# A change to a kernel

A Trainium2 kernel in raw Bass. Each change is traced through the code before it is run; then its result is given, and at the end why.

## The inputs

From the reference program:

~~~python
D_MODEL = 1024
BATCH = 1
SEQ = 256
DEPTH = 2
EPS = 1e-6
ROPE_THETA = 10000.0
D_FF = 2816
CONV_K = 4
BLOCK = 128
D_MIX = 2 * D_MODEL
SSD_WIDTH = D_MIX // 2
SSD_HEAD_DIM = 64
SSD_HEADS = SSD_WIDTH // SSD_HEAD_DIM
SSD_GROUPS = 2
SSD_STATE = 128
SSD_CONV_DIM = SSD_WIDTH + 2 * SSD_GROUPS * SSD_STATE
SSD_CHUNK = 128
ML_WIDTH = D_MIX - SSD_WIDTH
ML_HEADS = 4
ML_V_DIM = ML_WIDTH // ML_HEADS
ML_QK_DIM = ML_V_DIM // 2
ML_CHUNK = 128
HY_SPLITS = (SSD_WIDTH, SSD_CONV_DIM, SSD_HEADS, ML_HEADS * ML_QK_DIM, ML_HEADS * ML_QK_DIM,
             ML_WIDTH, ML_WIDTH, ML_HEADS, ML_HEADS)
HY_IN = sum(HY_SPLITS)
ATT_HEAD_DIM = 64
ATT_HEADS = D_MODEL // ATT_HEAD_DIM
IDX_HEADS = ATT_HEADS // 2
IDX_DIM = ATT_HEAD_DIM
TOPK_MAX = 256
SA_SPLITS = (ATT_HEADS * ATT_HEAD_DIM, ATT_HEAD_DIM, ATT_HEAD_DIM, IDX_HEADS * IDX_DIM, IDX_DIM, IDX_HEADS)
SA_IN = sum(SA_SPLITS)
N_EVEN = (DEPTH + 1) // 2
N_ODD = DEPTH // 2
GRID_W = 64
NA_HEADS = 8
NA_HEAD_DIM = 64
def setup_inputs(seed=0):
    out = dict(first_inputs(seed))
    for name, value in second_inputs(seed + 1).items():
        if name != "x":
            out[name + "_2"] = value
    return out
def setup_inputs(seed=0):
    import zlib
    import numpy as np
    out = dict(_drawn_inputs(seed))
    spreads = {}
    factors = {'hy_conv_b': 2.89,
     'hy_d_skip': 3.611,
     'hy_igate_bias': 64.0,
     'hy_mlstm_norm': 3.438,
     'sa_q_norm': 8.0,
     'sa_k_norm': 8.0,
     'na_q_norm_2': 8.0,
     'na_k_norm_2': 8.0,
     'na_rpb_2': 5.971,
     'gla_gf_up_2': 2.669,
     'gla_gf_bias_2': 22.546,
     'gla_gb_bias_2': 43.04,
     'gla_out_norm_2': 3.886,
     'mla_cq_norm_2': 8.0,
     'mla_ckv_norm_2': 8.0,
     'mla_q_norm_2': 8.0,
     'mla_k_norm_2': 8.0,
     'ffn2_norm_2': 2.696,
     'gla_gb_up_2': 8.0}
    for name, (base, spread) in spreads.items():
        noise = np.random.default_rng([zlib.crc32(name.encode()), seed]).standard_normal(out[name].shape)
        drawn = base * np.exp(spread * noise) if base else spread * noise
        out[name] = __import__('jax').numpy.asarray(drawn.astype(out[name].dtype))
    for name, factor in factors.items():
        out[name] = (out[name] * factor).astype(out[name].dtype)
    return out
~~~

## The kernel

This version passes the check below. Parts that the changes do not touch are left out, as marked.

~~~python
from contextlib import ExitStack
import concourse.bass as bass
import numpy as np
from concourse import mybir
F32 = mybir.dt.float32
F32R = mybir.dt.float32r
BF16 = mybir.dt.bfloat16
I32 = mybir.dt.int32
ALU = mybir.AluOpType
ACT = mybir.ActivationFunctionType
AX = mybir.AxisListType
P = 128
S = 256
TT = S // P
D = 1024
KD = D // P
FF = 2816
# ... lines 18 to 21 left out
SLOTS = 4
LEAD = 3
SLOT = 2048
COLS = 256
CHUNKS = FF // COLS
FF_K = FF // P
DOWN_KS = ((0, 8), (8, 16), (16, FF_K))
# ... lines 29 to 51 left out
SA_TILES = (4, 5, 6, 0, 1, 2, 3)
SA_W = [min(COLS, SA_IN - i * COLS) for i in SA_TILES]
# ... lines 54 to 77 left out
C_ID, C_CAUS_T, C_INV = 0, 128, 256
# ... lines 79 to 83 left out
FFN_PIECES = [SLOT] * FFN_UP + [COLS * (k1 - k0) for _ in range(4) for k0, k1 in DOWN_KS]
MIXER_PIECES = [[SLOT] * (6 + 4 + 12 + 8), [KD * w for w in SA_W] + [SLOT] * 4]
MIXER_PIECES += [[(k1 - k0) * 2 * Z_HALF for k0, k1 in Z_FIRST_KS] + [SLOT] * 2 + [2 * MLA_H * MLA_QK] + [SLOT] * 11
                 + [SLOT] * (3 * (4 + 2) + 4)] * 2
STAGES = 3 * len(MIXER_PIECES)
# ... lines 89 to 132 left out
        self.see, self.banks, self.piece = Tally(), Banks(), 0
# ... lines 134 to 139 left out
def two_blocks(nc, A, out):
    with ExitStack() as ctx:
# ... lines 142 to 145 left out
        xT = sb("xT", [P, KD, S])
        hT = sb("hT", [P, 2, KD, S], F32R)
        with ExitStack() as m:
            raw = sb("raw", [P, SLOTS, SLOT], where=m)
        part_lo = sb("part_lo", [P, SLOTS, SLOT], F32R)
        part_hi = sb("part_hi", [P, SLOTS, SLOT], F32R)
# ... lines 152 to 181 left out
        x_tok = squares[:, :].rearrange("p (a d) -> p a d", a=TT)
        gdec = sb("gdec", [P, 2, 2, 4])
        heads4 = sb("heads4", [ML_H, 1])
        acc = ctx.enter_context(nc.psum_tensor("acc", [P, 4, 512], F32))
        bank = ctx.enter_context(nc.psum_tensor("bank", [P, 4, 512], F32))
# ... lines 187 to 194 left out
        with ExitStack() as m:
            ff = sb("ff", [P, 2, FF_K, S], F32R, where=m)
# ... lines 197 to 288 left out
        raw_in = [sem(f"raw_in{i}") for i in range(SLOTS)]
# ... lines 290 to 293 left out
        piece_done = sem("piece_done")
# ... lines 295 to 318 left out
        out_done = sem("out_done")
# ... lines 320 to 322 left out
        down_low, down_added, first_full, first_ready = (
            sem("down_low_rows"), sem("down_added"), sem("last_pair_first_full"), sem("last_pair_first_ready"))
        out_full = sem("out_full")
        acc_full, acc_taken = sem("acc_full"), sem("acc_taken")
        x_ready, hT_hi, hT_ready = sem("x_ready"), sem("hT_hi"), sem("hT_ready")
# ... lines 328 to 339 left out
        x_token = sem("x_token")
# ... lines 341 to 346 left out
        steps = {n: sem(f"{n}_step") for n in ("pe", "act", "dve", "pool", "sp")}
        ident = const[:, C_ID:C_ID + P]
# ... lines 349 to 376 left out
        def load(t, src):
# ... lines 378 to 381 left out
            dst = raw[:, n % SLOTS, 0:k * src.shape[2]].rearrange("p (k c) -> p k c", k=k)
            t.e.dma_start(dst, src).then_inc(raw_in[n % SLOTS], 16)
# ... lines 384 to 391 left out
        def split_hi(t, n):
            if n < len(PIECES):
                size = PIECES[n]
                t.e.wait_ge(raw_in[n % SLOTS], 16 * (n // SLOTS + 1))
                t.e.activation(part_hi[:, n % SLOTS, 0:size], raw[:, n % SLOTS, 0:size], ACT.Copy).then_inc(hi_ready, 1)
        def split_lo(t, n):
            if n < len(PIECES):
                size = PIECES[n]
                t.e.wait_ge(hi_ready, n + 1)
                t.e.tensor_tensor(part_lo[:, n % SLOTS, 0:size], raw[:, n % SLOTS, 0:size],
                                  part_hi[:, n % SLOTS, 0:size].bitcast(F32), ALU.subtract).then_inc(lo_ready, 1)
# ... lines 403 to 408 left out
        def through(t):
            return SLOTS + t.piece
        def arrived(t):
# ... lines 412 to 414 left out
            return n % SLOTS
        def slot_cols(s, part, w=COLS):
            return parts[part][:, s, 0:KD * w].rearrange("p (k c) -> p k c", k=KD)
# ... lines 418 to 435 left out
        def ffn_sync(t, wg, wu, wd):
# ... lines 437 to 447 left out
            for b in range(4):
                for k0, k1 in DOWN_KS:
                    load(t, down[:, k0:k1, b * COLS:(b + 1) * COLS])
        def up_banks(c, which):
            return (acc if c % 2 else bank)[:, 2 * which:2 * which + 2, :]
        def high_of(banks):
            return banks[:, :, 0:S]
        def low_of(banks):
            return banks[:, :, S:2 * S]
        def down_banks(b):
# ... lines 458 to 473 stand in the diff
            def narrow(f, ks):
                for k in ks:
                    if f == 0:
                        hi_k(k)
                    pe.matmul(up_banks(0, 0)[:, f, 0:S], slot_cols(s, 1)[:, k, f * P:(f + 1) * P], hT[:, 0, k, :],
                              start=(k == 0), stop=False, skip_group_check=True)
            def both(f, ks):
                for k in ks:
                    if f == 0:
                        both_k(k)
                    mm = pe.matmul(up_banks(0, 0)[:, f, :].rearrange("p (h s) -> p h s", h=2),
                                   slot_cols(s, 0)[:, k, f * P:(f + 1) * P], hT[:, :, k, :], start=False,
                                   stop=(k == KD - 1), skip_group_check=True)
                return mm
            for f in range(2):
                narrow(f, range(0, KD - 2))
                both(f, range(0, KD - 2))
            for k in (KD - 2, KD - 1):
                for f in range(2):
                    narrow(f, (k,))
# ... lines 494 to 496 left out
        def ffn_up_opening(t, hi_k, both_k):
            pe = t.e
            for g in range(2):
                ks = range(g * KD // 2, (g + 1) * KD // 2)
# ... lines 501 to 504 left out
                for f in range(2):
                    for k in ks:
                        if f == 0:
                            hi_k(k)
                        pe.matmul(up_banks(0, 0)[:, f, 0:S], slot_cols(0, 1)[:, k, f * P:(f + 1) * P], hT[:, 0, k, :],
                                  start=(k == 0), stop=False, skip_group_check=True)
                for k in ks:
                    both_k(k)
                    for f in range(2):
                        mm = pe.matmul(up_banks(0, 0)[:, f, :].rearrange("p (h s) -> p h s", h=2),
                                       slot_cols(0, 0)[:, k, f * P:(f + 1) * P], hT[:, :, k, :], start=False,
                                       stop=(k == KD - 1), skip_group_check=True)
            mm.then_inc(piece_done, 1)
        def down_tile(pe, rows_hl, moving, d, first, last, passes=PASSES):
            for g, w in passes:
                mm = pe.matmul(acc[:, d // 2, (d % 2) * S:(d % 2 + 1) * S], rows_hl(w)[:, d * P:(d + 1) * P], moving(g),
# ... lines 521 to 538 stand in the diff
            all_taken(t)
            if k == 0:
                ffn_up_opening(t, *hT_waits(t))
            else:
                ffn_up_first(t, arrived(t), *hT_waits(t))
            ffn_up(t, 0, arrived(t), 1, between=lambda: root_col_tensor(t, acc[:, 3, :]))
            done = CHUNKS * k
            for c in range(1, CHUNKS):
                for which in range(2):
                    s = arrived(t)
                    if c == 1 and which == 0:
                        pe.wait_ge(acc_taken, 4 * t.acc_uses)
                    if c == 1 and which == 1:
# ... lines 552 to 555 left out
                    if c > 1:
                        pe.wait_ge(up_out if which else gate_out, done + c - 1)
                    if c == 2 and which == 1:
                        pe.wait_ge(root_row_ready, t.roots)
                    ffn_up(t, c, s, which)
            last_of_acc, last_of_bank = done + CHUNKS - 1, done + CHUNKS
            room = ((gate_out, last_of_acc), (gate_out, last_of_bank), (up_out, last_of_bank), (up_out, last_of_acc))
            for b in range(4):
                for j, (k0, k1) in enumerate(DOWN_KS):
                    s = arrived(t)
                    if j == 0:
                        pe.wait_ge(*room[b])
# ... lines 568 to 584 stand in the diff
            for c in range(CHUNKS):
                n = CHUNKS * k + c
                v = silu_gate[:, c % 2, :]
                act.wait_ge(piece_done, SLOTS + p + 2 * c + 1)
                if c:
                    act.wait_ge(gate_out, n)
                else:
                    act.wait_ge(sums_ready, 3 * (k // 2) + 2 * (k % 2) + 1)
                act.activation(low_rows[:, 0, :, :], low_of(up_banks(c, 0)), ACT.Copy).then_inc(gate_low, 1)
# ... lines 594 to 597 left out
                act.wait_ge(piece_done, SLOTS + p + 2 * c + 2)
                if c:
                    act.wait_ge(up_out, n)
                act.activation(low_rows[:, 1, :, :], low_of(up_banks(c, 1)), ACT.Copy).then_inc(up_low, 1)
# ... lines 602 to 612 left out
                act.activation(ff[:, 0, 2 * c:2 * c + 2, :], v.rearrange("p (f s) -> p f s", f=2), ACT.Copy)\
# ... lines 614 to 616 left out
        def ffn_down_scalar(t, at):
            act = t.e
            def high(k):
                act.activation(hT[:, 0, k, :], xT[:, k, :], ACT.Copy, scale=gain[:, at + k:at + k + 1]).then_inc(hT_hi, 1)
            def low_out(f0, f1):
                act.activation(down_rows[:, f0:f1, :], low_of(down_banks(b))[:, f0:f1, :], ACT.Copy).then_inc(down_low, 1)
            for b in range(4):
                next_hi(t)
                next_hi(t)
                if at is None and b:
                    x_out_scalar(t, b - 1)
                if b < 3:
                    act.wait_ge(piece_done, SLOTS + t.piece + 1)
                    low_out(0, 2)
                    next_hi(t)
                    act.wait_ge(x_ready, t.see(x_ready))
                    if at is not None:
# ... lines 634 to 646 stand in the diff
                if at is not None:
                    act.activation(square_rows[:, b, :, :], xT[:, 2 * b:2 * b + 2, :], ACT.Square).then_inc(x_squares, 1)
            next_hi(t)
# ... lines 650 to 658 stand in the diff
            for c in range(CHUNKS):
                n = CHUNKS * k + c
                v = silu_gate[:, c % 2, :].rearrange("p (f s) -> p f s", f=2)
                dve.wait_ge(piece_done, SLOTS + p + 2 * c + 1)
                dve.wait_ge(gate_low, n + 1)
                dve.tensor_tensor(v, high_of(up_banks(c, 0)), low_rows[:, 0, :, :], ALU.add).then_inc(gate_out, 1)
                if c == 0:
                    next_lo(t)
# ... lines 667 to 671 left out
                dve.wait_ge(piece_done, SLOTS + p + 2 * c + 2)
                dve.wait_ge(up_low, n + 1)
                dve.tensor_tensor(up_rows, high_of(up_banks(c, 1)), low_rows[:, 1, :, :], ALU.add).then_inc(up_out, 1)
# ... lines 675 to 687 left out
                dve.tensor_tensor(ff[:, 1, 2 * c:2 * c + 2, :], v, ff[:, 0, 2 * c:2 * c + 2, :].bitcast(F32), ALU.subtract)\
                    .then_inc(gated_ready, 1)
                if c == 1 and k == 0:
                    setup_vector(t)
        def ffn_down_vector(t, at):
            dve = t.e
            def added(k0, k1, sig):
                v, f0, f1 = xT[:, k0:k1, :], k0 % 2, k0 % 2 + k1 - k0
                dve.wait_ge(down_low, t.see(down_low))
                dve.scalar_tensor_tensor(v, high_of(down_banks(b))[:, f0:f1, :], 0.5, v, ALU.mult, ALU.add)\
                    .then_inc(down_added, 1)
# ... lines 699 to 704 stand in the diff
                                         hT[:, 0, k, :].bitcast(F32), ALU.mult, ALU.subtract).then_inc(hT_ready, 1)
            for b in range(4):
                next_lo(t)
                next_lo(t)
                if b < 3:
                    dve.wait_ge(piece_done, SLOTS + t.piece + 1)
                    added(2 * b, 2 * b + 2, x_ready)
                    next_lo(t)
                    if at is not None:
                        low(2 * b)
# ... lines 715 to 725 stand in the diff
                    dve.wait_ge(x_squares, t.see(x_squares))
                    if b:
                        t.link(dve.tensor_tensor(square_rows[:, 0, :, :], square_rows[:, 0, :, :], square_rows[:, b, :, :],
                                                 ALU.add))
            if at is not None:
                dve.tensor_tensor(sums[:, :], squares[:, 0:S], squares[:, S:2 * S], ALU.add).then_inc(sums_ready, 1)
            next_lo(t)
        def acc_is_free(t):
# ... lines 734 to 745 left out
        def root_row_tensor(t, out):
            pe = t.e
            pe.wait_ge(root_col_ready, t.see(root_col_ready))
            for a in range(TT):
                mm = pe.matmul(out[:, a * P:(a + 1) * P], root_col[:, a:a + 1].to_broadcast([P, P]), ident,
# ... lines 751 to 753 left out
        def pre_scalar(t, at):
            act = t.e
            for b in range(4):
                act.wait_ge(x_ready, t.see(x_ready))
                for k in (2 * b, 2 * b + 1):
                    act.activation(hT[:, 0, k, :], xT[:, k, :], ACT.Copy, scale=gain[:, at + k:at + k + 1])\
                        .then_inc(hT_hi, 1)
            act.activation(squares[:, :], xT[:, :, :].rearrange("p k s -> p (k s)"), ACT.Square).then_inc(x_squares, 1)
# ... lines 762 to 768 left out
        def acc_filled(t, b, all_told=False):
            if b < 3 or all_told:
                t.e.wait_ge(acc_full, t.see(acc_full))
            else:
                t.e.wait_ge(piece_done, SLOTS + t.piece + 2)
        def add_vector(t, b, scale):
            dve = t.e
            acc_filled(t, b, scale is None)
            v = xT[:, 2 * b:2 * b + 2, :]
# ... lines 778 to 781 left out
            ins.then_inc(x_ready, 1)
            dve.wait_ge(x_ready, t.see(x_ready))
            dve.sem_inc(acc_taken, 1)
            t.see(acc_taken)
        def pre_vector(t, at, scale):
# ... lines 787 to 789 left out
            def low(b):
                dve.wait_ge(hT_hi, t.see(hT_hi, 2))
                for k in (2 * b, 2 * b + 1):
                    dve.scalar_tensor_tensor(hT[:, 1, k, :], xT[:, k, :], gain[:, at + k:at + k + 1],
                                             hT[:, 0, k, :].bitcast(F32), ALU.mult, ALU.subtract).then_inc(hT_ready, 1)
# ... lines 795 to 868 left out
        def flip_tensor(t, src, n, rows_out=P, order=None):
            pe, out = t.e, []
            pe.wait_ge(flip_src, t.see(flip_src))
            for k0 in range(0, n, 2):
                b = claim(t)
                out.append((taken[b], t.banks.uses[b]))
                for k in range(k0, min(k0 + 2, n)):
                    for a in range(TT):
                        o = (k - k0) * S + a * P
                        mm = pe.transpose(bank[0:rows_out, b, o:o + P], src(k, a), ident if order is None else order)
                mm.then_inc(full[b], 1)
            return out
        def flip_out(t, dst, n, scale, rows_out, mine):
            for k0 in range(0, n, 2):
# ... lines 883 to 886 left out
                ks = range(k0, min(k0 + 2, n))
                if not callable(scale):
                    parts = [(dst[0:rows_out, k0:k0 + len(ks), :],
                              bank[0:rows_out, b, 0:len(ks) * S].rearrange("p (k s) -> p k s", s=S), scale)]
                else:
                    parts = [(dst[0:rows_out, k, :], bank[0:rows_out, b, (k - k0) * S:(k - k0 + 1) * S], scale(k))
                             for k in ks]
# ... lines 894 to 939 left out
        def project_tensor(t, widths, feature_major=False, h_waits=None, root=False):
            pe = t.e
            for i, w in enumerate(widths):
                s = arrived(t)
                b = claim(t, by_piece=True)
                def product(a, k, p, q, first, last, both=False):
                    if feature_major:
                        return pe.matmul(bank[:, b, a * S:(a + 1) * S], slot_cols(s, q)[:, k, a * P:(a + 1) * P],
                                         hT[:, p, k, :], start=first, stop=last)
                    return pe.matmul(bank[:, b, a * COLS:a * COLS + w], hT[:, p, k, a * P:(a + 1) * P],
                                     slot_cols(s, q, w)[:, k, :], start=first, stop=last, skip_group_check=both)
                if h_waits:
                    for ks in (range(KD - 1), range(KD - 1, KD)):
                        for a in range(2):
                            for k in ks:
# ... lines 955 to 958 left out
                            for k in ks:
# ... lines 960 to 982 left out
        def pair_tensor(t, pair, g, s=None, parts=range(TT)):
# ... lines 984 to 986 left out
            for a in parts:
                for k in range(4):
                    for p, q in PASSES:
                        mm = pe.matmul(bank_of(pair[a]), hT[:, p, 4 * g + k, a * P:(a + 1) * P],
# ... lines 991 to 996 left out
        def pair_scalar(t, pair, dst, done, func=ACT.Copy, scale=root_col):
            for a in range(TT):
                if a == 0:
                    t.e.wait_ge(full[pair[0]], t.banks.filled[pair[0]])
                else:
                    t.e.wait_ge(piece_done, SLOTS + done)
# ... lines 1003 to 1070 left out
        def out_piece(t, actT, k0, first=False, last=False):
            pe = t.e
            s = arrived(t)
            for d in range(KD):
                for k in (k0, k0 + 1):
                    mm = down_tile(pe, lambda w: slot_rows(s, w)[:, k - k0, :], lambda g: actT[:, g, k, :], d,
                                   first and k == k0, last and k != k0)
# ... lines 1078 to 1080 left out
        def hybrid_tensor(t):
# ... lines 1082 to 1087 left out
            def gates(ks, passes):
                for k in ks:
                    for p, q in passes:
                        (low_k if q else hi_k)(k)
                        mm = pe.matmul(bank[0:GATES, b, 0:S], w_gates_s[:, p, k, :], hT[:, q, k, :],
# ... lines 1093 to 1109 left out
            for h in range(2):
                pe.wait_ge(hy_xs, h + 1)
                for c in range(TT):
                    b = claim(t)
                    for k in range(4):
                        mm = pe.transpose(bank[:, b, k * P:(k + 1) * P], conv[:, 4 * h + k, c * P:(c + 1) * P], ident)
                    mm.then_inc(full[b], 1)
            b = claim(t)
            for g in range(SSD_G):
                mm = pe.transpose(bank[:, b, g * P:(g + 1) * P], conv[:, 8 + g, 0:P], ident)
# ... lines 1120 to 1131 left out
            def spread(n, h):
                b = claim(t)
                for j in range(2):
                    pe.matmul(bank[:, b, j * S:(j + 1) * S], picks[:, h + j:h + j + 1].to_broadcast([P, P]),
                              split_rows[:, n, :], start=(j == 0), stop=False, skip_group_check=True)
                pe.matmul(bank_of(b).rearrange("p (k n) -> p k n", k=4), hy_ident[:, :], masks, start=False, stop=True,
                          skip_group_check=True).then_inc(full[b], 1)
# ... lines 1139 to 1192 left out
            for h in range(ML_H):
                mm = pe.transpose(bank[:, b, h * P:(h + 1) * P], mk[:, h, 0:P], ident)
# ... lines 1195 to 1240 left out
            def flip(src, made, ks=range(0, 8, 2)):
                written = []
                for k0 in ks:
                    made(k0)
                    b = claim(t)
                    for k in (k0, k0 + 1):
                        for a in range(TT):
                            o = (k - k0) * S + a * P
                            mm = pe.transpose(bank[:, b, o:o + P], src(k, a), ident)
# ... lines 1250 to 1257 left out
            for k0 in range(0, 8, 2):
                pe.wait_ge(*y_made[k0 // 2])
                out_piece(t, yT, k0, first=(k0 == 0))
# ... lines 1261 to 1263 left out
            for k0 in range(0, 8, 2):
                pe.wait_ge(*h_made[k0 // 2])
                out_piece(t, hT, k0, last=(k0 == 6))
        def hybrid_scalar(t):
# ... lines 1268 to 1293 left out
            def v_out(dst):
                b = t.banks.take(by_piece=True)
                act.wait_ge(piece_done, SLOTS + t.piece + 1)
# ... lines 1297 to 1407 left out
        def hybrid_vector(t):
# ... lines 1409 to 1423 left out
            def xbc_out(i, b, piece):
                dve.wait_ge(piece_done, SLOTS + piece)
# ... lines 1426 to 1437 left out
            first = []
# ... lines 1439 to 1563 left out
            k1 = qk_bank()
# ... lines 1565 to 1831 left out
        def sparse_scalar(t):
            act = t.e
            tiles = [sa[:, :, i * COLS:i * COLS + w] for i, w in zip(SA_TILES, SA_W)]
# ... lines 1835 to 1837 left out
            def out_of(j, b=None):
# ... lines 1839 to 1841 left out
                act.wait_ge(piece_done, SLOTS + n0 + j + 1)
# ... lines 1843 to 1863 left out
            first = out_of(3)
# ... lines 1865 to 1867 left out
            act.wait_ge(*first)
# ... lines 1869 to 1877 left out
            squares_of(tiles[4], 4).then_inc(squares_ready, 1)
# ... lines 1879 to 1893 left out
            squares_of(tiles[5], 0).then_inc(sa_late_squares, 1)
# ... lines 1895 to 1914 left out
            for j in range(1, SA_H // 2 + 2):
# ... lines 1916 to 1919 left out
                if j == 1:
                    act.wait_ge(*last)
                    squares_of(tiles[6], 4).then_inc(sa_late_squares, 1)
# ... lines 1923 to 1925 left out
                if j > 1:
                    act.wait_ge(sa_value, j - 1)
                    act.activation(hT[:, 0, j - 2, :], bank[:, value_bank, 0:S], ACT.Copy).then_inc(sa_out_hi, 1)
# ... lines 1929 to 1942 left out
        def sparse_vector(t):
# ... lines 1944 to 1997 left out
            first = head_views(sa, 0, 8)
# ... lines 1999 to 2135 left out
        def branch_tensor(t, k0, second_half=None):
# ... lines 2137 to 2201 left out
        def na_tensor(t, l, pair):
# ... lines 2203 to 2234 left out
            for i in range(NA_H + 3):
# ... lines 2236 to 2246 left out
                if i >= 4 and i % 2 == 0:
# ... lines 2248 to 2251 left out
                    for st in range(TT):
                        for h in (h0, h0 + 1):
                            r = lo(h)
                            mm = pe.matmul(acc[r:r + 64, 3, 0:S], z[:, st, Z_NV + h * 64:Z_NV + (h + 1) * 64],
                                           soft_pT[:, h % 2, st * S:(st + 1) * S], start=(st == 0), stop=(st == TT - 1),
                                           skip_group_check=True)
# ... lines 2258 to 2385 left out
        def gla_tensor(t, l):
# ... lines 2387 to 2416 left out
            for parity in range(2):
                b = claim(t)
                r = 64 * parity
                for j in range(2):
                    h = 2 * j + parity
                    for a in range(TT):
                        o = (j * TT + a) * P
                        pe.matmul(bank[:, b, o:o + P], a_in[:, h, a, :], z[:, a, Z_GV + h * P:Z_GV + (h + 1) * P],
                                  start=True, stop=False, skip_group_check=True)
                        for d, c in (((0, 1), (1, 0), (1, 1)), ((0, 2), (0, 3), (1, 2)))[a]:
                            n = c - 1 if d == 0 else 2 - c
                            mm = pe.matmul(bank[64 * (c % 2):64 * (c % 2) + 64, b, o:o + P],
                                           ep[r:r + 64, d, j, c * 64:(c + 1) * 64], gst[r:r + 64, d, j, n, :],
                                           start=False, stop=False, skip_group_check=True)
# ... lines 2431 to 2462 left out
        def gla_vector(t, l):
# ... lines 2464 to 2466 left out
            for d in range(2):
# ... lines 2468 to 2470 left out
                for n in range(3):
                    c = n if d == 0 else 3 - n
                    for j in range(2):
                        o = (2 * j + n // 2) * P
                        added = bank[:, of_half[c % 2], o:o + P]
                        if n == 0:
                            ins = dve.tensor_copy(gst[:, d, j, 0, :], added)
                        else:
                            ins = dve.scalar_tensor_tensor(gst[:, d, j, n, :], gst[:, d, j, n - 1, :],
                                                           gdec[:, d, j, c:c + 1], added, ALU.mult, ALU.add)
# ... lines 2481 to 2515 left out
        def mla_tensor(t, l, go_made):
# ... lines 2517 to 2530 left out
            for i in range(MLA_H + 3):
                if i < MLA_H and i % 2 == 0:
                    pair = []
                    for h in (i, i + 1):
                        b = claim(t)
                        pair.append(b)
                        for a in range(TT):
                            pe.matmul(bank[:, b, a * S:(a + 1) * S], lqT[:, h, a * P:(a + 1) * P], lkT[:, h, :],
                                      start=(a == 0), stop=False, skip_group_check=True)
                    for a in range(TT):
                        for h, b in zip((i, i + 1), pair):
                            r = 64 * (h % 2)
                            mm = pe.matmul(bank[:, b, a * S:(a + 1) * S], lqrT[r:r + 64, h // 2, a * P:(a + 1) * P],
                                           lkrT[r:r + 64, h // 2, :], start=False, stop=True, skip_group_check=True)
# ... lines 2545 to 2548 left out
                if 0 <= h < MLA_H:
                    pe.wait_ge(mla_norm, MLA_H * l + h + 1)
                    b = claim(t)
                    for st in range(TT):
                        for a in range(TT):
                            o = st * S + a * P
                            mm = pe.transpose(bank[:, b, o:o + P], soft[:, h % 3, a, st * P:(st + 1) * P], ident)
# ... lines 2556 to 2570 left out
        def mla_scalar(t, l):
            act = t.e
            pair = None
            def fill(i):
# ... lines 2575 to 2579 left out
                elif i < 5:
# ... lines 2581 to 2654 left out
        def triple_tensor(t, l):
# ... lines 2656 to 2659 left out
            first = [claim(t, by_piece=(j == 3)) for j in range(4)]
            for n, (k0, k1) in enumerate(Z_FIRST_KS):
                s = arrived(t)
                for j, b in enumerate(first):
                    a, c = j // 2, j % 2 * Z_HALF
                    for k in range(k0, k1):
                        for p, q in PASSES:
                            if j == 0:
                                (low_k if p else hi_k)(k)
                            mm = pe.matmul(bank[:, b, 0:Z_HALF], hT[:, p, k, a * P:(a + 1) * P],
                                           slot_part(s, q, k1 - k0, 2 * Z_HALF)[:, k - k0, c:c + Z_HALF],
                                           start=(k == 0 and p + q == 0), stop=(k == KD - 1 and p == 1))
                    if k1 == KD and j < 3:
# ... lines 2673 to 2679 left out
            for b in first:
# ... lines 2681 to 2684 left out
            for d in range(2):
                for a in range(TT):
                    mm = pe.transpose(acc[0:16, 1, d * S + a * P:d * S + (a + 1) * P],
                                      z[:, a, Z_GL + 16 * d:Z_GL + 16 * d + 16], ident)
# ... lines 2689 to 2697 left out
            for i, n in enumerate((3, 4)):
# ... lines 2699 to 2736 left out
            def flip_mix(half):
                pe.wait_ge(mix_ready, t.see(mix_ready))
                for k0 in (4 * half, 4 * half + 2):
                    b = claim(t)
                    for k in (k0, k0 + 1):
                        for a in range(TT):
                            mm = pe.transpose(bank[:, b, (k - k0) * S + a * P:(k - k0) * S + (a + 1) * P],
                                              mix[:, a, k * P:(k + 1) * P], ident)
                    mm.then_inc(full[b], 1)
                    banks.append(evicted(t, b))
            def out_tile(s, d, k, passes=PASSES):
                return down_tile(pe, lambda w: slot_rows(s, w)[:, k % 2, :], lambda g: hT[:, g, k, :], d, k == 0,
# ... lines 2749 to 2778 left out
        def triple_scalar(t, l):
            act = t.e
            first = [t.banks.take(by_piece=(j == 3)) for j in range(4)]
# ... lines 2782 to 2784 left out
            for j, b in enumerate(first):
# ... lines 2786 to 2788 left out
                else:
                    act.wait_ge(piece_done, SLOTS + t.piece + 1)
                act.activation(z[:, a, o:o + Z_HALF], bank[:, b, 0:Z_HALF], ACT.Copy, scale=root_col[:, a:a + 1])\
                    .then_inc(taken[b], 1)
            for b in first:
# ... lines 2794 to 2812 left out
            for i, n in enumerate((3, 4)):
# ... lines 2814 to 2873 left out
            for k0 in range(0, KD, 2):
# ... lines 2875 to 2877 left out
                act.activation(hT[:, 0, k0:k0 + 2, :], halves(b), ACT.Copy, scale=0.5).then_inc(mix_hi, 1)
# ... lines 2879 to 2882 left out
        def triple_vector(t, l):
# ... lines 2884 to 2908 left out
            for at, table in zip((R_MQ, R_MK), tables):
                lo, hi = (rows[:, at + P + n:at + P + n + 32].unsqueeze(1).to_broadcast([P, TT, 32]) for n in (0, 32))
                for n, (c, g) in enumerate(((cos, lo), (sin, hi), (sin, lo), (cos, hi))):
# ... lines 2912 to 2936 left out
            def turn(lo, hi, table, out_lo, out_hi, tmp):
                for n, v in enumerate((lo, hi, lo, hi)):
# ... lines 2939 to 2989 left out
            for k0 in range(0, KD, 2):
# ... lines 2991 to 2995 left out
                dve.scalar_tensor_tensor(hT[:, 1, k0:k0 + 2, :], halves(b), 0.5, hT[:, 0, k0:k0 + 2, :].bitcast(F32),
# ... lines 2997 to 3019 left out
        def setup_vector(t):
# ... lines 3021 to 3024 left out
            dve.tensor_copy(hy_ident[:, :], ident)
# ... lines 3026 to 3045 left out
        block = ctx.enter_context(nc.Block())
        @block.sync
        def _(sp):
            t = Thread(sp, steps["sp"])
            for half in range(2):
                c = slice(half * 512, (half + 1) * 512)
                sp.dma_start(x_tok[:, :, c], A["x"][0].rearrange("(a p) d -> p a d", p=P)[:, :, c]).then_inc(x_in[half], 16)
            for n in range(4):
# ... lines 3054 to 3064 stand in the diff
            smalls.append((dst, src))
        at = 0
        for name in ("ffn_norm", "mix_norm", "ffn1_norm_2", "mix_norm_2", "ffn2_norm_2"):
            v = A[name].rearrange("l i (k p) -> (l i k) p", p=P) if len(A[name].shape) == 3 else \
                A[name].rearrange("l (k p) -> (l k) p", p=P)
            small(gain_rows[at:at + v.shape[0], 0, :], v)
            at += v.shape[0]
        at = 0
# ... lines 3073 to 3101 left out
        def _(act):
            t = Thread(act, steps["act"])
            act.dma_start(ident, A["constants"][:, 0:P]).then_inc(ident_in, 16)
# ... lines 3105 to 3108 left out
            for b in range(4):
                act.wait_ge(x_ready, t.see(x_ready))
                for k in (2 * b, 2 * b + 1):
                    act.activation(hT[:, 0, k, :], xT[:, k, :], ACT.Copy, scale=gain[:, k:k + 1]).then_inc(hT_hi, 1)
# ... lines 3113 to 3115 left out
            act.activation(squares[:, :], xT[:, :, :].rearrange("p k s -> p (k s)"), ACT.Square).then_inc(x_squares, 1)
# ... lines 3117 to 3125 left out
        def _(pool):
# ... lines 3127 to 3134 left out
            pool.wait_ge(piece_done, SLOTS + len(FFN_PIECES) + len(MIXER_PIECES[0]) - 7)
# ... lines 3136 to 3138 left out
            def layer_rows(l):
                for d, v in enumerate((A["gla_gf_bias_2"], A["gla_gb_bias_2"])):
# ... lines 3141 to 3143 left out
                for d, v in enumerate((A["gla_gf_up_2"], A["gla_gb_up_2"])):
# ... lines 3145 to 3147 left out
            def pieces_through(n):
                return SLOTS + sum(len(FFN_PIECES) + len(m) for m in MIXER_PIECES[:n + 1]) + n * len(FFN_PIECES)
# ... lines 3150 to 3186 left out
        def _(dve):
# ... lines 3188 to 3199 left out
            def low_part(k):
                if k % 2 == 0:
                    dve.wait_ge(hT_hi, t.see(hT_hi, 2))
                dve.scalar_tensor_tensor(hT[:, 1, k, :], xT[:, k, :], gain[:, k:k + 1], hT[:, 0, k, :].bitcast(F32),
# ... lines 3204 to 3229 left out
        def _(pe):
            t = Thread(pe, steps["pe"])
            t.acc_uses = t.roots = 0
            pe.sem_inc(piece_done, SLOTS)
            pe.wait_ge(setup_v, 1)
            pe.wait_ge(ident_in, 16)
            for c in range(4):
# ... lines 3237 to 3243 left out
                for k in (2 * c, 2 * c + 1):
                    for a in range(TT):
                        mm = pe.transpose(acc[:, c, (k % 2) * S + a * P:(k % 2) * S + (a + 1) * P],
                                          x_tok[:, a, k * P:(k + 1) * P], ident)
# ... lines 3248 to 3276 left out
~~~

## The check

Each version is built for the chip and then run in the instruction-level simulator with its race detector on. The run must end, and the outputs must be finite and agree with the reference within bounds. A version can fail by a data race, a semaphore race, a deadlock, NaN or inf, wrong values, a read of memory that it has not written, or a refusal by the build. The simulator fills memory that was never written with NaN and refuses most reads of bytes that still belong to an earlier tile.

## Change 1, to the kernel above

~~~diff
--- before.py
+++ after.py
@@ -458,16 +458,29 @@
             return (acc, bank, bank, acc)[b][:, (0, 0, 2, 2)[b]:(2, 2, 4, 4)[b], :]
         def ffn_up(t, c, s, which, between=None):
             pe = t.e
-            for f in range(2):
-                b = up_banks(c, which)[:, f, :]
-                for k in range(KD):
-                    pe.matmul(b.rearrange("p (h s) -> p h s", h=2), slot_cols(s, 0)[:, k, f * P:(f + 1) * P],
-                              hT[:, :, k, :], start=(k == 0), stop=False, skip_group_check=True)
-                for k in range(KD):
-                    mm = pe.matmul(b[:, 0:S], slot_cols(s, 1)[:, k, f * P:(f + 1) * P], hT[:, 0, k, :],
-                                   start=False, stop=(k == KD - 1), skip_group_check=True)
-                if between and f == 0:
+            tiles = up_banks(c, which)
+            narrow_first = which == 0
+            def wide(first):
+                for f in range(2):
+                    for k in range(KD):
+                        mm = pe.matmul(tiles[:, f, :].rearrange("p (h s) -> p h s", h=2),
+                                       slot_cols(s, 0)[:, k, f * P:(f + 1) * P], hT[:, :, k, :], start=(first and k == 0),
+                                       stop=(not first and k == KD - 1), skip_group_check=True)
+                return mm
+            def narrow(first):
+                for f in range(2):
+                    for k in range(KD):
+                        mm = pe.matmul(tiles[:, f, 0:S], slot_cols(s, 1)[:, k, f * P:(f + 1) * P], hT[:, 0, k, :],
+                                       start=(first and k == 0), stop=(not first and k == KD - 1), skip_group_check=True)
+                return mm
+            if narrow_first:
+                narrow(True)
+                mm = wide(False)
+            else:
+                wide(True)
+                if between:
                     between()
+                mm = narrow(False)
             mm.then_inc(piece_done, 1)
         def ffn_up_first(t, s, hi_k, both_k):
             pe = t.e
@@ -521,18 +534,36 @@
                                start=(first and d % 2 == 0 and g + w == 0), stop=(last and g == 1),
                                skip_group_check=True)
             return mm
-        def ffn_down(t, k, b, s, ks, on_first=None):
+        def ffn_down(t, b, s, k0, k1, split_end):
             pe = t.e
-            for f in range(2):
-                out = down_banks(b)[:, f, :]
-                for i in ks:
-                    pe.matmul(out.rearrange("p (h s) -> p h s", h=2), slot_cols(s, 0)[:, i - ks.start, f * P:(f + 1) * P],
-                              ff[:, :, i, :], start=(i == 0), stop=False, skip_group_check=True)
-                for i in ks:
-                    mm = pe.matmul(out[:, 0:S], slot_cols(s, 1)[:, i - ks.start, f * P:(f + 1) * P], ff[:, 0, i, :],
-                                   start=False, stop=(i == FF_K - 1), skip_group_check=True)
-                if on_first and f == 0:
-                    on_first(mm)
+            tiles = down_banks(b)
+            narrow_first = (3 * b + k0 // 8) % 2 == 0
+            def wide(f, first):
+                for k in range(k0, k1):
+                    mm = pe.matmul(tiles[:, f, :].rearrange("p (h s) -> p h s", h=2),
+                                   slot_cols(s, 0)[:, k - k0, f * P:(f + 1) * P], ff[:, :, k, :], start=(first and k == 0),
+                                   stop=(not first and k == FF_K - 1), skip_group_check=True)
+                return mm
+            def narrow(f, first):
+                for k in range(k0, k1):
+                    mm = pe.matmul(tiles[:, f, 0:S], slot_cols(s, 1)[:, k - k0, f * P:(f + 1) * P], ff[:, 0, k, :],
+                                   start=(first and k == 0), stop=(not first and k == FF_K - 1), skip_group_check=True)
+                return mm
+            if split_end:
+                wide(0, True)
+                narrow(0, False).then_inc(first_full, 1)
+                wide(1, True)
+                mm = narrow(1, False)
+            elif narrow_first:
+                narrow(0, True)
+                narrow(1, True)
+                wide(0, False)
+                mm = wide(1, False)
+            else:
+                wide(0, True)
+                wide(1, True)
+                narrow(0, False)
+                mm = narrow(1, False)
             mm.then_inc(piece_done, 1)
         def ffn_tensor(t, k):
             pe = t.e
@@ -568,17 +599,21 @@
                     if b == 0:
                         pe.wait_ge(gated_ready, done + (k1 + 1) // 2)
                     split_end = b == 3 and j == len(DOWN_KS) - 1
-                    ffn_down(t, k, b, s, range(k0, k1), (lambda mm: mm.then_inc(first_full, 1)) if split_end else None)
+                    ffn_down(t, b, s, k0, k1, split_end)
                     if k == 7 and b and j == 0:
                         out_flip_tensor(t, b - 1)
         def out_flip_tensor(t, b):
             pe = t.e
-            pe.wait_ge(x_ready, 4 * STAGES + b + 1)
-            for a in range(TT):
-                for k in range(2):
+            for k in range(2):
+                if b == 3 and k == 0:
+                    pe.wait_ge(first_ready, 8)
+                else:
+                    pe.wait_ge(x_ready, 4 * STAGES + b + 1)
+                for a in range(TT):
                     mm = pe.transpose(down_banks(b)[:, 0, a * S + k * P:a * S + (k + 1) * P],
                                       xT[:, 2 * b + k, a * P:(a + 1) * P], ident)
-            mm.then_inc(out_full, 1)
+                if b == 3 or k:
+                    mm.then_inc(out_full, 1)
         def ffn_scalar(t, k):
             act = t.e
             p = t.piece
@@ -634,13 +669,9 @@
                         high(2 * b)
                         high(2 * b + 1)
                 else:
-                    act.wait_ge(first_full, t.see(first_full))
-                    low_out(0, 1)
+                    act.wait_ge(first_ready, t.see(first_ready))
                     if at is not None:
-                        act.wait_ge(first_ready, t.see(first_ready))
                         high(2 * b)
-                    act.wait_ge(piece_done, SLOTS + t.piece + 1)
-                    low_out(1, 2)
                     act.wait_ge(x_ready, t.see(x_ready))
                     if at is not None:
                         high(2 * b + 1)
@@ -650,9 +681,10 @@
             if at is None:
                 x_out_scalar(t, 3)
         def x_out_scalar(t, b):
-            t.e.wait_ge(out_full, b + 1)
-            t.e.activation(x_tok[:, :, b * S:(b + 1) * S], down_banks(b)[:, 0, :].rearrange("p (a c) -> p a c", a=TT),
-                           ACT.Copy).then_inc(x_token, 1)
+            tiles = down_banks(b)[:, 0, :].rearrange("p (a c) -> p a c", a=TT)
+            for c, w in ((0, P), (P, P)) if b == 3 else ((0, S),):
+                t.e.wait_ge(out_full, b + 1 + c // P)
+                t.e.activation(x_tok[:, :, b * S + c:b * S + c + w], tiles[:, :, c:c + w], ACT.Copy).then_inc(x_token, 1)
         def ffn_vector(t, k):
             dve = t.e
             p = t.piece
@@ -699,6 +731,12 @@
                 dve.wait_ge(down_added, t.see(down_added))
                 dve.scalar_tensor_tensor(v, down_rows[:, f0:f1, :], 0.5, v, ALU.mult, ALU.add).then_inc(sig, 1)
                 dve.wait_ge(sig, t.see(sig))
+            def both_added(f, sig):
+                v = xT[:, 2 * b + f, :]
+                dve.scalar_tensor_tensor(v, low_of(down_banks(b))[:, f, :], 0.5, v, ALU.mult, ALU.add).then_inc(down_added, 1)
+                dve.wait_ge(down_added, t.see(down_added))
+                dve.scalar_tensor_tensor(v, high_of(down_banks(b))[:, f, :], 0.5, v, ALU.mult, ALU.add).then_inc(sig, 1)
+                dve.wait_ge(sig, t.see(sig))
             def low(k):
                 dve.wait_ge(hT_hi, t.see(hT_hi))
                 dve.scalar_tensor_tensor(hT[:, 1, k, :], xT[:, k, :], gain[:, at + k:at + k + 1],
@@ -715,11 +753,11 @@
                         low(2 * b + 1)
                 else:
                     dve.wait_ge(first_full, t.see(first_full))
-                    added(2 * b, 2 * b + 1, first_ready)
+                    both_added(0, first_ready)
                     if at is not None:
                         low(2 * b)
                     dve.wait_ge(piece_done, SLOTS + t.piece + 1)
-                    added(2 * b + 1, 2 * b + 2, x_ready)
+                    both_added(1, x_ready)
                     if at is not None:
                         low(2 * b + 1)
                 if at is not None:
@@ -3054,11 +3092,11 @@
                 ffn_sync(t, *FFNS[2 * n][:3])
                 MIXERS[n][1](t, *MIXERS[n][5])
                 ffn_sync(t, *FFNS[2 * n + 1][:3])
-            for b in range(4):
-                sp.wait_ge(x_token, b + 1)
-                sp.dma_start(out[0].rearrange("(a p) d -> p a d", p=P)[:, :, b * S:(b + 1) * S],
-                             x_tok[:, :, b * S:(b + 1) * S]).then_inc(out_done, 16)
-            sp.wait_ge(out_done, 64)
+            for n, (c, w) in enumerate(((0, S), (S, S), (2 * S, S), (3 * S, P), (3 * S + P, P))):
+                sp.wait_ge(x_token, n + 1)
+                sp.dma_start(out[0].rearrange("(a p) d -> p a d", p=P)[:, :, c:c + w],
+                             x_tok[:, :, c:c + w]).then_inc(out_done, 16)
+            sp.wait_ge(out_done, 80)
         SA_LATER, LAYER_LATER = 3, 6
         smalls = []
         def small(dst, src):
~~~

### Trace

1. The hunks, in order.
   - `ffn_up`: both f tiles get a wide pass (columns 0:512) and a narrow pass (0:256). The narrow pass comes first when `which == 0`; `between` now runs between the passes.
   - `ffn_down`: same split, order by `(3 * b + k0 // 8) % 2`; a `split_end` form increments `first_full`.
   - `ffn_tensor`: new call arguments.
   - `out_flip_tensor`: loop order k, then a; for b = 3 two waits and two `out_full` increments.
   - `ffn_down_scalar`: b = 3 loses `low_out` and the `first_full` and `piece_done` waits.
   - `x_out_scalar`: two reads for b = 3.
   - `ffn_down_vector`: new `both_added` for b = 3, reading PSUM twice.
   - SP: five output DMAs, `out_done` 80.

2. `ffn_up`, which = 0. Does the narrow start lose anything? `tiles[:, f, :]` is 512 fp32, one 2 KiB bank per f. `narrow(True)` at k = 0 has start, which by the Trainium skill's PSUM page clears the written bits of the whole bank and overwrites columns 0:256. `wide(False)` has start=False: columns 0:256 add, columns 256:512 have clear bits, so k = 0 overwrites and k = 1..7 add. The stop falls on wide k = 7. For which = 1, wide starts at k = 0 over 512 columns and narrow adds to 0:256. Interleaving f = 0 and f = 1 is harmless because they are separate banks.

3. `between` is passed only with which = 1 and c = 0, whose tiles are `bank` 2:4, while it writes `acc[:, 3, :]`. It is still called exactly once, in a branch that is taken. Closed.

4. `ffn_down` order. DOWN_KS is (0,8), (8,16), (16,22), so k0 // 8 = 0, 1, 2. Start needs `first and k == 0`, so only j = 0 starts. b = 0, j = 0: narrow first, start at k = 0, then wide fills the low half over clear bits. b = 1, j = 0: 3 is odd, wide first. b = 2, j = 1: 7 is odd, wide first, no start as k is 8..15. b = 3, j = 2 is `split_end`: wide(0), narrow(0) with `first_full`, wide(1), narrow(1) with `piece_done`. Slot index k - k0 runs 0..7 or 0..5. All columns are accumulated once per term.

5. Does `first_full` cover all of tile 0? The increment sits on the last matmul of narrow(0); matmuls complete in program order as the skill's TensorE page states. PE then writes only `acc` bank 3, while DVE's `both_added(0, ...)` reads `acc` bank 2. No shared bank.

6. `both_added` operands: `low_of(down_banks(b))[:, f, :]` is [P, 256] in PSUM, `v` is [P, 256] in SBUF. One PSUM input, SBUF output: legal. Between the two instructions stands `dve.wait_ge(down_added, ...)`, and after the second a wait on `sig`. `both_added(1, x_ready)` follows the wait on `piece_done`, so tile 1 is finished.

7. Semaphore counts for one FFN. `down_low`: ACT gives one for each b < 3, and DVE's `added` waits once for each b < 3; three on both sides. `down_added`: 3 from `added`, 2 from `both_added`, each seen by DVE. `first_ready`: one per FFN. `x_ready`: four per FFN. ACT now calls `t.see(first_ready)` unconditionally, giving 8 in the last FFN; eight FFNs (MIXER_PIECES has four entries, two FFNs each) produce 8. No hang here.

8. Does ACT lose protection by dropping its waits at b = 3? It no longer touches `down_rows` or the PSUM there. `high(2 * b)` reads `xT` after `first_ready`, and `high(2 * b + 1)` after `x_ready`; DVE increments both after its last write of those rows. Closed.

9. The output tail. `out_flip_tensor(t, b - 1)` is printed for b = 0, 1, 2; the call for b = 3 is on a line left out, but the function's b = 3 branches and SP's `x_token` count of 5 require it. STAGES = 12, so 4 * STAGES = 48 and the b = 3 wait is `x_ready` 52; `first_ready` must reach 8.

10. k = 0, b = 3: after `first_ready` 8, both DVE reads of `acc` bank 2 have finished, so the transposes into `down_banks(3)[:, 0, a * S : a * S + P]`, columns 0:128 and 256:384 of `acc` bank 2, do not meet DVE, which is on bank 3. `if b == 3 or k` then raises `out_full` to 4.

11. k = 1, b = 3: PE waits only on `x_ready` 52, then transposes into columns 128:256 and 384:512 of the same tile index 0, so again `acc` bank 2. `out_full` becomes 5 afterwards.

12. ACT at the same time. `x_out_scalar(t, 3)`, first trip c = 0: `wait_ge(out_full, 4)`, then a Copy of `tiles[:, :, 0:128]`, reading `acc` bank 2 on all partitions. Second trip waits for `out_full` 5. Question: is the first read ordered against PE's k = 1 writes? PE waits on nothing that ACT raises between its k = 0 and k = 1 transposes; ACT's first trip waits on nothing after k = 0. ACT does pass `x_ready` 52 before reaching `x_out_scalar`, but that is the same event that releases PE's k = 1. Both are let go together, with `out_full` 4 normally already there.

13. The bytes are disjoint, 0:128 against 128:256, but the bank and all four quadrants are the same. The skill's PSUM page says a TensorE write and a ScalarE read in one bank × quadrant collide even at disjoint columns, and that guarding must be by bank. The old code made one `out_full` increment after all four transposes, so ACT read only when PE had finished that bank; the split removes that order.

14. The rest. For b < 3, `if b == 3 or k` increments once after k = 1, so `out_full` is 1, 2, 3 and ACT reads S columns in one piece. `x_token` reaches 5: three plus two. SP's slices cover 0:256, 256:512, 512:768, 768:896, 896:1024; five DMAs give 80. Each reads `x_tok` columns already written under its token. Nothing else fails.

15. Weighing. The accumulate order, the direct PSUM adds and the counters hold. The one fault is step 12: PE's k = 1 transposes into `acc` bank 2 against ACT's first half read of that bank, unordered and released by the same semaphore value. Values would be right byte for byte without a collision, so the forecast is an unordered PSUM bank conflict. The remaining doubt is whether the detector judges by bank or by byte.

Verdict before the run: it fails with a data race (chance of passing: 12 in 100).

### Result

The version failed with a data race.

~~~text
PsumBankConflict: PSUM bank conflict (core 0): Activation READ(acc) and the earlier PE WRITE(acc) both use PSUM bank 2, partitions 0-31, and nothing orders them: the earlier instruction is PE instruction #13590 and engine Activation is only synchronized with PE instructions through #13588.
Prior Instruction I-23443 :  PE Matmult out=[dt.float32@acc_set+1408:[[2048, 128], [1, 128]]] in=[dt.float32@const_set:[[288, 128], [1, 128]], dt.float32@xT_set+1920:[[2048, 128], [1, 128]]] start_tensor_calc=True stop_tensor_calc=True is_transpose=True tile_size=(128, 128) tile_position=(0, 0)  update:S[out_full]++1
Current Instruction I-3671 : ACT Activation wait:S[out_full]>=4 out=[dt.float32@squares_set+768:[[2048, 128], [1024, 2], [1, 128]]] in=[dt.float32@acc_set+1024:[[2048, 128], [256, 2], [1, 128]], 0, 1, 0] func=ActivationFunctionType.Copy  update:S[x_token]++1
~~~

## Trying a fix

Step 12 found this. PE #13590 is the last k = 1 transpose, at acc+1408; Activation, having waited for `out_full` 4, is ordered only through #13588. Both halves use `acc` bank 2. The second half needs another bank: bank 3, free at `x_ready` 52.

~~~diff
--- before.py
+++ after.py
@@ -611,5 +611,5 @@
                     pe.wait_ge(x_ready, 4 * STAGES + b + 1)
                 for a in range(TT):
-                    mm = pe.transpose(down_banks(b)[:, 0, a * S + k * P:a * S + (k + 1) * P],
+                    mm = pe.transpose(down_banks(b)[:, k if b == 3 else 0, a * S + k * P:a * S + (k + 1) * P],
                                       xT[:, 2 * b + k, a * P:(a + 1) * P], ident)
                 if b == 3 or k:
@@ -682,8 +682,9 @@
                 x_out_scalar(t, 3)
         def x_out_scalar(t, b):
-            tiles = down_banks(b)[:, 0, :].rearrange("p (a c) -> p a c", a=TT)
+            tiles = down_banks(b).rearrange("p f (a c) -> p f a c", a=TT)
             for c, w in ((0, P), (P, P)) if b == 3 else ((0, S),):
                 t.e.wait_ge(out_full, b + 1 + c // P)
-                t.e.activation(x_tok[:, :, b * S + c:b * S + c + w], tiles[:, :, c:c + w], ACT.Copy).then_inc(x_token, 1)
+                t.e.activation(x_tok[:, :, b * S + c:b * S + c + w], tiles[:, c // P, :, c:c + w],
+                               ACT.Copy).then_inc(x_token, 1)
         def ffn_vector(t, k):
             dve = t.e
~~~

For b = 3, k = 1 now writes `acc` bank 3 while ACT reads bank 2. `x_ready` 52 follows DVE's last read of bank 3, and ACT reads it only after `out_full` 5. For b < 3, c is 0, so tile 0 is still used. No count changes. The remaining risks are the extra axis in `rearrange` and a fault hidden behind this one in the output tail; both look small. Chance of passing: 91 in 100.

The patched version passed the check.

The run confirms that the two halves no longer conflict and that nothing else fails the check; the patched version was not run on a chip. The patch cures the fault: the second half goes to the other tile of `down_banks(3)`. No wait is added, and both signals and both reads stay. A wait of PE on `x_token` 4 before the k = 1 transposes would also order them, but would give up the overlap.

## Why change 1 failed

The rule that decides the case is in the Trainium skill's PSUM page, and the message applies it: a TensorE write and a ScalarE read need order by bank and quadrant, not by byte. Before the change, `out_full` was raised once per b, after all four transposes, and that single signal kept ACT's read behind every write to the bank.

A run on a chip would go wrong if the accesses overlapped: the page measures TensorE write with ScalarE read as an error, disjoint columns included, and colliding reads as mostly wrong data (this kernel was not run on a chip).

The trace in hindsight. Steps 12 and 13 decided it, and both hold. The result settles step 15's doubt: the detector judges by bank.

Step 9 rested on the left-out call for b = 3; the message's `S[out_full]>=4` and the transpose at acc+1408 confirm that it ran. The patched version keeps the counts of step 14, `x_token` 3 + 2 = 5 and `out_done` 5 × 16 = 80, and its pass bears them out.

To carry over. When one completion signal over a PSUM bank is split into two so that a reader can start early, check that the later TensorE writes go to another bank or quadrant than the early read, or wait until that read has finished, since disjoint columns of one bank and quadrant still collide.
